# A change to a kernel

A Trainium2 kernel in raw Bass. Each change is traced through the code before it is run; then its result is given, and at the end why.

## The inputs

From the reference program:

~~~python
D_MODEL = 1024
BATCH = 1
SEQ = 256
DEPTH = 2
HEAD_DIM = 64
S5_WIDTH = D_MODEL // 4
S5_GROUP = 16
S5_GROUPS = S5_WIDTH // S5_GROUP
S5_STATE = 64
MOBA_WIDTH = 3 * D_MODEL // 8
MOBA_HEADS = MOBA_WIDTH // HEAD_DIM
GDN_WIDTH = 3 * D_MODEL // 8
GDN_HEADS = GDN_WIDTH // HEAD_DIM
MIX_WIDTH = S5_WIDTH + MOBA_WIDTH + GDN_WIDTH
IN_SIZES = (S5_WIDTH, MOBA_WIDTH, MOBA_WIDTH, MOBA_WIDTH,
            GDN_WIDTH, GDN_WIDTH, GDN_WIDTH, GDN_WIDTH, GDN_HEADS, GDN_HEADS)
IN_COLS = sum(IN_SIZES)
MOBA_BLOCK = 256
MOBA_TOPK = 3
MOBA_QBLOCK = 32
GDN_CHUNK = 64
CONV_WIDTH = 4
D_FF = 7 * D_MODEL // 2
N_EXPERTS = 8
TOP_K = 2
N_DENSE = (DEPTH + 1) // 2
N_MOE = DEPTH // 2
DEEPNORM_ALPHA = (2 * DEPTH) ** 0.25
DEEPNORM_BETA = (8 * DEPTH) ** -0.25
LN_EPS = 1e-5
RMS_EPS = 1e-6
kernel_name = "hymba_s5_moba_gdn_deepnorm_moe"
F32 = jnp.float32
~~~

The reference program's inputs, by name, type and shape:

~~~text
x: float32 [1, 256, 1024]
w_in: float32 [2, 1024, 2956]
w_out: float32 [2, 1024, 1024]
s5_lam_re: float32 [2, 16, 64]
s5_lam_im: float32 [2, 16, 64]
s5_log_dt: float32 [2, 16]
s5_b_re: float32 [2, 16, 64, 16]
s5_b_im: float32 [2, 16, 64, 16]
s5_c_re: float32 [2, 16, 16, 64]
s5_c_im: float32 [2, 16, 16, 64]
s5_d: float32 [2, 16, 16]
s5_glu_w: float32 [2, 256, 256]
s5_glu_b: float32 [2, 256]
gdn_conv_w: float32 [2, 4, 1152]
gdn_a_log: float32 [2, 6]
gdn_dt_bias: float32 [2, 6]
gdn_norm_w: float32 [2, 64]
ln1_g: float32 [2, 1024]
ln1_b: float32 [2, 1024]
ln2_g: float32 [2, 1024]
ln2_b: float32 [2, 1024]
ffn_w_gate: float32 [1, 1024, 3584]
ffn_w_up: float32 [1, 1024, 3584]
ffn_w_down: float32 [1, 3584, 1024]
moe_router: float32 [1, 1024, 8]
moe_w_gate: float32 [1, 8, 1024, 3584]
moe_w_up: float32 [1, 8, 1024, 3584]
moe_w_down: float32 [1, 8, 3584, 1024]
~~~

## The kernel

This version passes the check below. Parts that the changes do not touch are left out, as marked.

~~~python
from contextlib import ExitStack
import numpy as np
import concourse.bass as bass
from concourse import mybir
ALU = mybir.AluOpType
ACT = mybir.ActivationFunctionType
F32 = mybir.dt.float32
F32R = mybir.dt.float32r
I32 = mybir.dt.int32
AX_X = mybir.AxisListType.X
P = 128
D = 1024
T = 256
L = 2
NB = T // P
KT = D // P
S5W, MBW, GDW = 256, 384, 384
HD = 64
NH = 6
CH = 64
NC = T // CH
ST = 8
FF = 3584
FC = FF // 512
NE = 8
ALPHA = float((2 * L) ** 0.25)
SCALE = HD ** -0.5
NEG = -1.0e30
C_U, C_Q, C_K, C_V = 0, 256, 640, 1024
C_G, C_Z = 1408, 2560
IN_COLS = 2956
ZAB = IN_COLS - C_Z
WIN = [(0, 512), (512, 512), (1024, 384), (1408, 512), (1920, 512), (2432, 524)]
SLOT = KT * 524
SLOTS = 4
PIECE = 2048
RAWS, PARTS = 7, 3
SEQ = [(w, 0, p) for w in "GU" for p in range(2)]
# ... lines 39 to 41 left out
AT = {key: r for r, key in enumerate(SEQ)}
NP = len(SEQ)
# ... lines 44 to 46 left out
CO = {n: 128 * i for i, n in enumerate(_names)} | {n: 128 * len(_names) + 64 * i for i, n in enumerate(_halves)}
C_REV = 128 * len(_names) + 64 * len(_halves)
C_EPS6, C_EPS5, C_HPI, C_ONE = C_REV + 8, C_REV + 9, C_REV + 10, C_REV + 11
CW = C_REV + 12
# ... lines 51 to 55 left out
    def put(name, v):
        n = CH if name in _halves else P
        c[:, CO[name]:CO[name] + n] = v
# ... lines 59 to 78 left out
PO, PW = {}, 0
# ... lines 80 to 83 left out
A_XT, A_SLOTS = 0, KT * T
A_ZS = A_SLOTS + SLOTS * SLOT
A_ZF = A_ZS + 12544
A_PHASE = A_ZF + 9248
ARENA = A_PHASE + 2 * ST * T
A_RAW = A_SLOTS
A_XS = A_RAW + RAWS * PIECE
A_HI = A_XS + 2 * D * NB
A_LO = A_HI + PARTS * PIECE
A_HT = A_LO + PARTS * PIECE
A_SG = A_HT + 4096
A_H = A_SG + 1024
A_PK = A_H + 1024
assert A_H + 1024 <= A_PHASE
O_BP, O_CP, O_M, O_S = 0, 2304, 4352, 8448
O_PT = 0
O_DT, O_U, O_T, O_A, O_MM, O_LA = 0, 1536, 3072, 4608, 6144, 9216
O_SQ, O_RN, O_TG = 4608, 6144, 7680
O_SIG = 12032
O_QKV, O_Z = 0, 2304
O_UT, O_QKM, O_MV, O_CIN, O_Y, O_GW = 3072, 3584, 5120, 5888, 8224, 8736
O_KV, O_KG, O_KD, O_UP, O_WT, O_VP, O_O, O_ST = 3072, 4608, 5376, 6144, 6912, 7680, 8448, 3072
def build(nc, x_in, w_in, w_out, consts, params, s5_b, glu_w, ln, wg, wu, wd, mg, mu, md, out):
    ctx = ExitStack()
    with ctx:
        def sb(name, cols, dt=F32):
            return ctx.enter_context(nc.sbuf_tensor(name, [P, cols], dt))
        sems = {}
        def sem(name):
            sems[name] = ctx.enter_context(nc.semaphore(name))
            return sems[name]
        arena = sb("arena", ARENA)
        arena_at = nc.sbuf_base - 4 * ARENA
        def parts(name, at, cols):
            return nc.alloc_sbuf_tensor_at(name, [P, cols], F32R, offset=arena_at + 4 * at)
# ... lines 119 to 131 left out
        ps = ctx.enter_context(nc.psum_tensor("ps", [P, 8, 512], F32))
        def C(name, rows=slice(0, P)):
            return cst[rows, CO[name]:CO[name] + (CH if name in _halves else P)]
        ident = C("ident")
        def slot(s):
            return arena[:, A_SLOTS + s * SLOT:A_SLOTS + (s + 1) * SLOT]
        def zs(o, n):
            return arena[:, A_ZS + o:A_ZS + o + n]
        def zf(o, n):
            return arena[:, A_ZF + o:A_ZF + o + n]
# ... lines 142 to 160 left out
        def by_pair(o):
            return zs(o, 12 * CH).rearrange("p (i c) -> p i c", i=12)
        def kk_col(i):
            return P * (i % 4 if i < 6 else i % 2 if i < 8 else i - 8)
        def chunk_rows(c):
            return slice(CH * c, CH * (c + 1))
        tg, dt_, U, Tm, A = by_pair(O_TG), by_pair(O_DT), by_pair(O_U), by_pair(O_T), by_pair(O_A)
        M = [by_pair(O_MM), by_pair(O_MM + 1536)]
        LA = zs(O_LA, 24 * CH).rearrange("p (i w c) -> p i w c", i=12, w=2)
# ... lines 170 to 177 left out
        S = zf(O_ST, 384).rearrange("p (j e) -> p j e", j=3)
        osq = up
        raw = [arena[:, A_RAW + PIECE * i:A_RAW + PIECE * (i + 1)] for i in range(RAWS)]
        hi = [parts(f"hi{i}", A_HI + PIECE * i, PIECE) for i in range(PARTS)]
        lo = [parts(f"lo{i}", A_LO + PIECE * i, PIECE) for i in range(PARTS)]
        xs = [parts(f"xs{i}", A_XS + NB * D * i, NB * D) for i in range(2)]
        xs_x = [t[:, :].rearrange("p (k t) -> p k t", k=KT) for t in xs]
# ... lines 185 to 192 left out
        def sm(a, n):
            return small[:, a:a + n]
# ... lines 195 to 203 left out
        def by_bh(t):
            return t.rearrange("p (r j b) -> p b j r", r=2, j=3)
        slot_loaded = [sem(f"slot_loaded_{s}") for s in range(SLOTS)]
        raw_loaded = [sem(f"raw_loaded_{s}") for s in range(RAWS)]
        hi_ready, lo_ready, piece_used = sem("hi_ready"), sem("lo_ready"), sem("piece_used")
# ... lines 209 to 238 left out
        up_psum_, up_evac, w_psum, w_evac = (sem(n) for n in ("up_psum", "up_evac", "w_psum", "w_evac"))
        s_zero, ws_psum, qs_psum, vp_ready, su_psum, s_ready, qs_used = (
            sem(n) for n in ("s_zero", "ws_psum", "qs_psum", "vp_ready", "su_psum", "s_ready", "qs_used"))
        av_psum, o_ready, o_sq, o_ss, o_std, og_ready, zw_ready = (
            sem(n) for n in ("av_psum", "o_ready", "o_sq", "o_ss", "o_std", "og_ready", "zw_ready"))
        ot_psum, mix_ready = sem("ot_psum"), sem("mix_ready")
        res_psum, ln_var, ln_std = sem("res_psum"), sem("ln_var"), sem("ln_std")
        xs_hi, xs_lo = sem("xs_hi"), sem("xs_lo")
        gate_silu, h_ready, ht_psum, ht_hi, ht_lo, down_part = (
            sem(n) for n in ("gate_silu", "h_ready", "ht_psum", "ht_hi", "ht_lo", "down_part"))
        lg_psum, gate_exp_in, gate_exp, sel_ready, pos_psum, route_ready = (
            sem(n) for n in ("lg_psum", "gate_exp_in", "gate_exp", "sel_ready", "pos_psum", "route_ready"))
        pick_ready, pickt_psum, pickt_evac = (sem(n) for n in ("pick_ready", "pickt_psum", "pickt_evac"))
        xg_psum, xg_hi, xg_lo, ye_hi, ye_lo, sc_out, sc_added = (
            sem(n) for n in ("xg_psum", "xg_hi", "xg_lo", "ye_hi", "ye_lo", "scatter_psum", "scatter_added"))
        out_ready, out_stored = sem("out_ready"), sem("out_stored")
        dve_step, act_step, pool_step = sem("dve_step"), sem("act_step"), sem("pool_step")
        def at(i, each, n):
            return n if i is None else i * each + (each + n)
        def blocks_of(i):
            return NB if i is None else 1
        AFTER_H = [AT["G", 1, 0]] + [AT["D", j - 1, 0] for j in range(1, FC)]
        def h_bank(i, j):
            return 6 if i is not None else 4 if j else 0
        class Order:
            def __init__(self, eng, s):
                self.eng, self.s, self.n = eng, s, 0
            def __call__(self, ins):
                ins.then_inc(self.s, 1)
                self.n += 1
            def wait(self):
                if self.n:
                    self.eng.wait_ge(self.s, self.n)
            def then(self, ins):
                self(ins)
                self.wait()
        def in_chunk(l, c):
            c0, n = WIN[c]
            return w_in[l].rearrange("(k p) n -> p k n", p=P)[:, :, c0:c0 + n], KT * n
        def tall(w, j):
            return w.rearrange("(k p) n -> p k n", p=P)[:, 4 * j:4 * (j + 1), :]
        def piece(wg_, wu_, wd_, r):
            w, j, p = SEQ[r]
            if w == "D":
                return wd_.rearrange("(k p) n -> p k n", p=P)[:, 4 * j + 2 * p:4 * j + 2 * p + 2, :]
            return (wg_ if w == "G" else wu_).rearrange("(k p) f -> p k f", p=P)[:, 4 * p:4 * p + 4,
                                                                                 512 * j:512 * (j + 1)]
        def tiles_of(t, r):
            return t[:, 0:PIECE].rearrange("p (k n) -> p k n", k=2 if SEQ[r][0] == "D" else 4)
        def slot_wide(s, n=512):
            return slot(s)[:, 0:KT * n].rearrange("p (k n) -> p k n", k=KT)
        def slot_tall(s):
            return slot(s)[:, 0:4096].rearrange("p (k n) -> p k n", k=4)
        block = ctx.enter_context(nc.Block())
        @block.sync
        def _(sp):
            def load_mixer(l):
                for c in range(8):
                    if c >= SLOTS:
                        sp.wait_ge(proj_psum, 13 * l + (2, 4, 6, 8)[c - SLOTS])
                    elif l and c < 3:
                        sp.wait_ge(lo_ready, (NP - 4, NP - 2, NP)[c])
                    elif l:
                        sp.wait_ge(piece_used, AT["U", FC - 1, 1] + 1)
                    dst, src = (slot_wide(c % SLOTS, WIN[c][1]), in_chunk(l, c)[0]) if c < 6 else \
                        (slot_tall(c % SLOTS), tall(w_out[l], c - 6))
                    sp.dma_start(dst, src).then_inc(slot_loaded[c % SLOTS], 16)
            def first_pieces(l, *w):
                for r in range(RAWS):
                    if r < 4:
                        sp.wait_ge(proj_psum, 13 * l + (10, 10, 13, 13)[r])
                    elif r < 6:
                        sp.wait_ge(wo_used, l + 1)
                    else:
                        sp.wait_ge(res_psum, 4 * (l + 1))
                    sp.dma_start(tiles_of(raw[r], r), piece(*w, r)).then_inc(raw_loaded[r], 16)
            def expert_weights(e):
                return [w[0, bass.ds(e, 1)].rearrange("one a b -> (one a) b") for w in (mg, mu, md)]
            def next_piece(i, r, *w):
                if r != RAWS + 1:
                    sp.wait_ge(lo_ready, at(i, NP, r - RAWS + 1 + (r == RAWS)))
                sp.dma_start(tiles_of(raw[r % RAWS], r % NP), piece(*w, r % NP)).then_inc(raw_loaded[r % RAWS], 16)
            def stream(first):
                with sp.Fori(first, first + NE - 1) as i:
                    own, following = expert_weights(i - first), expert_weights(i - (first - 1))
                    for r in range(RAWS, NP + RAWS):
                        next_piece(i, r, *(own if r < NP else following))
                for r in range(RAWS, NP):
                    next_piece(first + NE - 1, r, *expert_weights(NE - 1))
            sp.dma_start(ident, consts[:, 0:P]).then_inc(ident_loaded, 16)
            sp.dma_start(x[:, 0, :], x_in[0, 0:P, :]).then_inc(x_loaded, 16)
            sp.dma_start(x[:, 1, :], x_in[0, P:T, :]).then_inc(x_loaded, 16)
# ... lines 331 to 384 left out
        def turn_forward(eng, step, t):
            tt = eng.tensor_tensor
            cs = cos_t[:, 4 * t:4 * t + 4, :].rearrange("p j t -> p (j t)")
            sn = sin_t[:, 4 * t:4 * t + 4, :].rearrange("p j t -> p (j t)")
            out_s = [states[r][:, 4 * t:4 * t + 4, :].rearrange("p j t -> p (j t)") for r in range(2)]
            step(tt(mt[0], mt[1], cs, ALU.mult))
            step.then(tt(mt[2], mt[3], sn, ALU.mult))
            step.then(tt(out_s[0], mt[0], mt[2], ALU.subtract))
            step(tt(mt[0], mt[3], cs, ALU.mult))
            step.then(tt(mt[2], mt[1], sn, ALU.mult))
            return tt(out_s[1], mt[0], mt[2], ALU.add)
        @block.gpsimd
        def _(pool):
# ... lines 398 to 404 left out
            for l in range(L):
                if l:
                    pool.wait_ge(piece_used, NP)
                    pool.dma_start(b_pad, s5_b[1]).then_inc(b_loaded, 16)
                    pool.dma_start(gw, glu_w[1]).then_inc(glu_loaded, 16)
# ... lines 410 to 436 left out
                for v in range(2, 6):
                    if v == 2:
                        pool.wait_ge(t_psum, 3 * (l + 1))
                        pool.wait_ge(u_ready, 3 * (l + 1))
                    if v > 2:
                        pool.wait_ge(a_psum, 15 * l + 3 * (v - 2))
                    pool.tensor_tensor(M[v % 2], LA[:, :, 1, :],
                                       C(f"lv{v}").unsqueeze(1).to_broadcast([P, 12, CH]), ALU.mult)\
                        .then_inc(m_ready, 1)
                pool.wait_ge(av_psum, NB * (l + 1))
                for r in range(PARTS):
                    pool.wait_ge(hi_ready, (0, NP)[l] + r + 1)
                    pool.tensor_tensor(lo[r][:, :], raw[r], hi[r][:, :].bitcast(F32), ALU.subtract).then_inc(lo_ready, 1)
                pool.wait_ge(x_ready, 2 * NB * l + NB)
                if l == 0:
                    pool.wait_ge(s5_params, 1)
                    phase_table(pool, step, 1)
                    pool.wait_ge(phase_ready, 2)
                pool.dma_start(lnrow, ln[2 * l + 1].partition_broadcast(P)).then_inc(ln_loaded, 16)
            pool.wait_ge(xt_psum, 20)
            pool.wait_ge(xs_lo, 4 + NB)
            pool.tensor_scalar(x, x, ALPHA, None, ALU.mult).then_inc(sc_added, 1)
        @block.scalar
        def _(act):
            af = nc.scalar.activation
            step = Order(act, act_step)
            def high_part(i, r):
                act.wait_ge(raw_loaded[r % RAWS], at(i, 16 * NP // RAWS, 16 * (r // RAWS + 1)))
                if i is not None or r >= PARTS:
                    act.wait_ge(piece_used, at(i, NP, r - PARTS + 1))
                af(hi[r % PARTS][:, :], raw[r % RAWS], ACT.Copy).then_inc(hi_ready, 1)
            def gathered(i):
                act.wait_ge(xg_psum, at(i, 2, 1))
                if i is None:
                    act.wait_ge(lg_psum, 1)
                else:
                    act.wait_ge(piece_used, at(i, NP, AT["U", FC - 1, 1] + 1))
                af(xg[0][:, :], ps[:, 2:4, :].rearrange("p a n -> p (a n)"), ACT.Copy).then_inc(xg_hi, 1)
            def channel_mixer(i, more):
                nb = blocks_of(i)
                hT = hT_d if i is None else hT_e
                for r in range(NP):
                    w, j, p = SEQ[r]
                    if r == NP - 1 and i is not None:
                        for c in range(2):
                            if c == 0:
                                act.wait_ge(down_part, i + 4)
                            else:
                                act.wait_ge(piece_used, at(i, NP, NP))
                            af(ye[0][:, 512 * c:512 * (c + 1)], ps[:, c, :], ACT.Copy).then_inc(ye_hi, 1)
                    if r + PARTS < NP:
                        high_part(i, r + PARTS)
                    elif more:
                        high_part(i + 1, r + PARTS - NP)
                    if (w, p) == ("G", 1):
                        act.wait_ge(piece_used, at(i, NP, r + 1))
                        if j:
                            act.wait_ge(h_ready, at(i, FC, j))
                        af(sg[:, 0:512 * nb], ps[:, 4:4 + nb, :].rearrange("p a n -> p (a n)"),
                           ACT.Silu).then_inc(gate_silu, 1)
                    if r in AFTER_H:
                        j = AFTER_H.index(r)
                        act.wait_ge(ht_psum, at(i, FC, j + 1))
                        src = ps[:, h_bank(i, j):h_bank(i, j) + nb, :].rearrange("p a n -> p (a n)")
                        af(hT[j % 2][0][:, :], src, ACT.Copy).then_inc(ht_hi, 1)
                    if i is not None and r == AT["G", 1, 1]:
                        act.wait_ge(pickt_psum, i + 1)
                        af(pickT[:, :], ps[:, 7, 0:T], ACT.Copy).then_inc(pickt_evac, 1)
                    if i is not None and r == AT["U", FC - 1, 1]:
                        gathered(i)
            for l in range(L):
                n_x = 2 * l
                for q in range(2):
                    act.wait_ge(xt_psum, 4 * n_x + q + 1)
                    af(xT[:, 2 * q:2 * q + 2, :], ps[:, q, :], ACT.Copy).then_inc(xt_act, 1)
                if l == 0:
                    act.wait_ge(par_loaded, 16)
# ... lines 514 to 520 left out
                def evac(n, *pairs):
                    act.wait_ge(proj_psum, 13 * l + n + 1)
                    for k, (dst, src) in enumerate(pairs):
                        ins = af(dst, src, ACT.Copy)
                        if k == len(pairs) - 1:
                            ins.then_inc(proj_evac, 1)
                        else:
                            step(ins)
# ... lines 529 to 550 left out
                for c in range(3):
                    if c == 2:
# ... lines 553 to 555 left out
                        for h in range(NH):
                            act.wait_ge(pt_psum, NH * l + h + 1)
                            af(pT[:, h, :], ps[:, (7, 0)[h % 2], 0:384], ACT.Copy).then_inc(pt_evac, 1)
                    act.wait_ge(conv_done, 2 * l + c + 1) if c < 2 else act.wait_ge(conv_v, l + 1)
                    af(qkv[:, 3 * c:3 * c + 3, :], qkv[:, 3 * c:3 * c + 3, :], ACT.Silu).then_inc(silu_done, 1)
# ... lines 561 to 580 left out
                act.wait_ge(gs_psum, l + 1)
                af(gsum, ps[:, 5, 0:48], ACT.Copy).then_inc(gs_evac, 1)
                act.wait_ge(gs_evac, l + 1)
                af(eg, gsum[:, 0:12], ACT.Exp).then_inc(gs_exp, 1)
# ... lines 585 to 591 left out
                for q, bank in enumerate((4, 5, 2)):
                    act.wait_ge(kv_psum, 3 * l + q + 1)
                    dst = zf(O_KV + 512 * q, 512)
                    af(dst, ps[:, bank, :], ACT.Copy).then_inc(kv_evac, 1)
                for n in range(15):
                    act.wait_ge(a_psum, 15 * l + n + 1)
                    g = n % 3
                    if n >= 3:
                        act.wait_ge(xy_psum, 15 * l + n - 2)
                    af(A[:, 4 * g:4 * g + 4, :], ps[:, (2, 5)[n % 2], 0:256].rearrange("p (i c) -> p i c", i=4), ACT.Copy)\
                        .then_inc(a_evac, 1)
                for c in range(2):
                    act.wait_ge(w_psum, 2 * l + c + 1)
                    af(w_by_chunk[:, c], ps[:, c, 0:384].rearrange("p (g s) -> p g s", g=6), ACT.Copy)\
                        .then_inc(w_evac, 1)
                for b in range(NB):
                    act.wait_ge(o_ready, NB * l + b + 1)
                    af(osq[:, b, :], o[:, b, :], ACT.Square).then_inc(o_sq, 1)
                    act.wait_ge(o_ss, NB * l + b + 1)
                    af(ss[:, 6 * b:6 * b + 6], ss[:, 6 * b:6 * b + 6], ACT.Sqrt, bias=cst[:, C_EPS6:C_EPS6 + 1],
                       scale=1.0 / HD).then_inc(o_std, 1)
                def norm(n):
                    for b in range(NB):
                        act.wait_ge(ln_var, NB * n + b + 1)
                        af(std[:, b:b + 1], mvar[:, 1:2], ACT.Sqrt, bias=cst[:, C_EPS5:C_EPS5 + 1])\
                            .then_inc(ln_std, 1)
                act.wait_ge(up_psum_, NB * (l + 1))
                for r in range(PARTS):
                    high_part(None if l == 0 else 0, r)
                norm(2 * l)
                if l == 0:
                    for q in range(4):
                        act.wait_ge(xt_psum, 4 * (n_x + 1) + q + 1)
                        af(xs_x[0][:, 2 * q:2 * q + 2, :], ps[:, (4, 3, 6, 7)[q], :], ACT.Copy).then_inc(xs_hi, 1)
                    channel_mixer(None, False)
                    norm(1)
            for b in range(NB):
                act.wait_ge(x_ready, 2 * NB + b + 1)
                af(xs[0][:, b * D:(b + 1) * D], x[:, b, :], ACT.Copy).then_inc(xs_hi, 1)
                for q in range(4 - 2 * b):
                    act.wait_ge(xt_psum, 12 + 4 * b + q + 1)
                    af(xT[:, 2 * q:2 * q + 2, b * P:(b + 1) * P],
                       ps[:, (4, 3, 6, 7)[q], :].rearrange("p (k t) -> p k t", k=2)[:, :, b * P:(b + 1) * P],
                       ACT.Copy).then_inc(xt_act, 1)
            act.wait_ge(gate_exp_in, 1)
            af(rt[:, 100:102], rt[:, 98:100], ACT.Exp).then_inc(gate_exp, 1)
# ... lines 638 to 653 left out
        def _(dve):
# ... lines 655 to 657 left out
            def pc(name, l, n):
                return par[:, PO[name] + l * n:PO[name] + (l + 1) * n]
            def s5_parameters():
                N = L * ST
# ... lines 662 to 756 left out
                                                    mt[2 * k][:, jj * T:(jj + 1) * T], 0.0, ALU.mult, ALU.add)
                        if (jj, k, t) == (3, 1, 0):
                            ins.then_inc(turned_back, 1)
                        else:
                            step(ins)
                if t:
                    step.wait()
                    turn_forward(v_, step, 1).then_inc(states_ready, 1)
                    dve.wait_ge(states_ready, l + 1)
            def norm(n, banks, sum_of):
                for b in range(NB):
                    dve.wait_ge(ln_loaded, 16 * (n + 1))
                    for c in range(2):
                        xc = x[:, b, 512 * c:512 * (c + 1)]
                        if banks is not None:
                            sum_of(2 * b + c)
                            step.then(stt(xc, xc, ALPHA, ps[:, banks[2 * b + c], :], ALU.mult, ALU.add))
                        step(v_.bn_stats(stats[:, 6 * c:6 * c + 6], xc))
                    step.wait()
                    if b:
                        dve.wait_ge(ln_std, NB * n + b)
                    v_.bn_aggr(mvar, stats).then_inc(ln_var, 1)
                    dve.wait_ge(ln_var, NB * n + b + 1)
                    step.then(stt(x[:, b, :], x[:, b, :], mvar[:, 0:1], lnrow[:, 0, :], ALU.subtract, ALU.mult))
                    dve.wait_ge(ln_std, NB * n + b + 1)
                    step.then(v_.reciprocal(rstd, std[:, b:b + 1]))
                    s_done = out_ready if n == 3 else x_ready
                    stt(x[:, b, :], x[:, b, :], rstd, lnrow[:, 1, :], ALU.mult, ALU.add).then_inc(s_done, 1)
                    dve.wait_ge(s_done, (0 if n == 3 else NB * n) + b + 1)
            def x_transposed(n, banks):
                for q in range(2, 4):
                    dve.wait_ge(xt_psum, 4 * n + q + 1)
                    v_.tensor_copy(xT[:, 2 * q:2 * q + 2, :], ps[:, banks[q], :]).then_inc(xt_dve, 1)
            def low_part(i, r):
                if i is None and r == PARTS:
                    dve.wait_ge(lo_ready, PARTS)
                dve.wait_ge(hi_ready, at(i, NP, r + 1))
                tt(lo[r % PARTS][:, :], raw[r % RAWS], hi[r % PARTS][:, :].bitcast(F32), ALU.subtract)\
                    .then_inc(lo_ready, 1)
            def pick_tokens(i):
                for b in range(NB):
                    where = pos[:, b, i:i + 1] if isinstance(i, int) else pos[:, b, bass.ds(i, 1)]
                    ts(pick[:, b, :], C("iota"), where, None, ALU.is_equal).then_inc(pick_ready, 1)
            def gathered(i):
                dve.wait_ge(xg_psum, at(i, 2, 2))
                bank = 6 if i is None else 2
                v_.tensor_copy(xg[1][:, :], ps[:, bank:bank + 2, :].rearrange("p a n -> p (a n)")).then_inc(xg_lo, 1)
            def channel_mixer(i, more):
                nb = blocks_of(i)
                hT = hT_d if i is None else hT_e
                def low_ahead(r):
                    if r + PARTS < NP:
                        low_part(i, r + PARTS)
                    elif more:
                        low_part(i + 1, r + PARTS - NP)
                for r in range(NP):
                    w, j, p = SEQ[r]
                    if (w, p) == ("U", 1):
                        dve.wait_ge(piece_used, at(i, NP, r + 1))
                        dve.wait_ge(gate_silu, at(i, FC, j + 1))
                        if j:
                            dve.wait_ge(ht_psum, at(i, FC, j))
                        tt(hh[:, 0:512 * nb], ps[:, 4 + nb:4 + 2 * nb, :].rearrange("p a n -> p (a n)"),
                           sg[:, 0:512 * nb], ALU.mult).then_inc(h_ready, 1)
                    if r == NP - 1 and i is not None:
                        for c in range(2):
                            dve.wait_ge(ye_hi, i * 2 + (c + 1))
                            half = slice(512 * c, 512 * (c + 1))
                            tt(ye[1][:, half], ps[:, c, :], ye[0][:, half].bitcast(F32), ALU.subtract)\
                                .then_inc(ye_lo, 1)
                        for k, bank in enumerate((2, 3, 7, 6)):
                            c, b = divmod(k, 2)
                            if k == 2:
                                low_ahead(r)
                            dve.wait_ge(sc_out, i * 4 + (k + 1))
                            xc = x[:, b, 512 * c:512 * (c + 1)]
                            stt(xc, ps[:, bank, :], comb[:, b, i:i + 1] if isinstance(i, int) else
                                comb[:, b, bass.ds(i, 1)], xc, ALU.mult, ALU.add).then_inc(sc_added, 1)
                        dve.wait_ge(sc_added, i * 4 + 5)
                    else:
                        low_ahead(r)
                    if r in AFTER_H:
                        j = AFTER_H.index(r)
                        dve.wait_ge(ht_hi, at(i, FC, j + 1))
                        src = ps[:, h_bank(i, j):h_bank(i, j) + nb, :].rearrange("p a n -> p (a n)")
                        tt(hT[j % 2][1][:, :], src, hT[j % 2][0][:, :].bitcast(F32), ALU.subtract)\
                            .then_inc(ht_lo, 1)
                    if i is not None and r == AT["G", 1, 1]:
                        dve.wait_ge(pickt_psum, i + 1)
                        pick_tokens(i + 1)
                    if i is not None and r == AT["D", FC - 2, 1]:
                        gathered(i)
            for l in range(L):
# ... lines 850 to 923 left out
                dve.wait_ge(gs_evac, l + 1)
                tt(ekl, gsum[:, 12:24], gsum[:, 0:12], ALU.subtract).then_inc(gs_dve, 1)
                idb = C("idc").unsqueeze(1).to_broadcast([P, 4, CH])
                dve.wait_ge(dt_exp, 2 * (l + 1))
# ... lines 928 to 941 left out
                for g in range(3):
                    ij = slice(4 * g, 4 * g + 4)
                    dve.wait_ge(m0_ready, 3 * l + g + 1)
                    tt(U[:, ij, :], idb, M[0][:, ij, :], ALU.subtract).then_inc(u_ready, 1)
                    dve.wait_ge(t_psum, 3 * l + g + 1)
                    tt(Tm[:, ij, :], idb, ps[:, (0, 6, 3)[g], 0:256].rearrange("p (i c) -> p i c", i=4),
                       ALU.subtract).then_inc(t_ready, 1)
                dve.wait_ge(kv_evac, 3 * (l + 1))
                dve.wait_ge(gs_exp, 3 * (l + 1))
# ... lines 951 to 961 left out
                for v in range(5):
                    for g in range(3):
# ... lines 964 to 970 left out
                        tt(U[:, i4, :], U[:, i4, :], ps[:, (4, 6, 7)[g], 0:256].rearrange("p (i c) -> p i c", i=4),
                           ALU.subtract).then_inc(xy_used, 1)
                for b in range(NB):
                    dve.wait_ge(up_psum_, NB * l + b + 1)
                    v_.tensor_copy(up[:, b, :], ps[:, (2, 5)[b], 0:384]).then_inc(up_evac, 1)
                def mixed(b):
                    dve.wait_ge(ot_psum, NB * l + b + 1)
                    v_.tensor_copy(xT[:, 5:8, b * P:(b + 1) * P],
                                   ps[:, 3 + b, 0:384].rearrange("p (j t) -> p j t", j=3)).then_inc(mix_ready, 1)
                for n in range(NC):
# ... lines 981 to 983 left out
                    dve.wait_ge(ws_psum, NC * l + n + 1)
                    tt(vp[rows, b, :], up[rows, b, :], ps[rows, 3, 0:384], ALU.subtract).then_inc(vp_ready, 1)
                    dve.wait_ge(qs_psum, NC * l + n + 1)
                    for r in range(2 if n < NC - 1 else 0):
# ... lines 988 to 998 left out
                        tt(S[hr, :, hr], S[hr, :, hr],
                           ps[hr, 6, 0:384].rearrange("p (j e) -> p j e", j=3)[:, :, hr], ALU.add)\
                            .then_inc(s_ready, 1)
                    if c:
                        dve.wait_ge(qs_used, NC * l + n + 1)
                        dve.wait_ge(av_psum, NB * l + b + 1)
                        tt(o[:, b, :], o[:, b, :], ps[:, 7, 0:384], ALU.add).then_inc(o_ready, 1)
                    if n < NC - 1:
                        dve.wait_ge(s_ready, 2 * ((NC - 1) * l + n + 1))
                    if n == NC - 1:
                        mixed(0)
                    if n < 2:
                        continue
                    b = n - 2
                    o3 = o[:, b, :].rearrange("p (h d) -> p h d", h=NH)
                    dve.wait_ge(o_sq, NB * l + b + 1)
                    v_.tensor_reduce(ss[:, 6 * b:6 * b + 6], osq[:, b, :].rearrange("p (h d) -> p h d", h=NH),
                                     AX_X, ALU.add).then_inc(o_ss, 1)
                    dve.wait_ge(o_std, NB * l + b + 1)
                    step.then(v_.reciprocal(rsum[:, 6 * b:6 * b + 6], ss[:, 6 * b:6 * b + 6]))
                    step.then(tt(o3, o3, rsum[:, 6 * b:6 * b + 6].unsqueeze(2).to_broadcast([P, NH, HD]), ALU.mult))
                    tt(o[:, b, :], o[:, b, :], zt[:, b, :], ALU.mult).then_inc(og_ready, 1)
                mixed(1)
                norm(2 * l, (0, 1, 2, 5), lambda q: dve.wait_ge(res_psum, 4 * l + q + 1))
                if l == 0:
                    for q in range(4):
                        dve.wait_ge(xs_hi, q + 1)
                        tt(xs_x[1][:, 2 * q:2 * q + 2, :], ps[:, (4, 3, 6, 7)[q], :].rearrange("p (k t) -> p k t", k=2),
                           xs_x[0][:, 2 * q:2 * q + 2, :].bitcast(F32), ALU.subtract).then_inc(xs_lo, 1)
                    channel_mixer(None, False)
                    norm(1, (0, 1, 2, 3), lambda q: dve.wait_ge(down_part, q + 1) if q < 3 else
                         dve.wait_ge(piece_used, NP))
            for q in range(2, 4):
                dve.wait_ge(xt_psum, 16 + q + 1)
                v_.tensor_copy(xT[:, 2 * q:2 * q + 2, P:T],
                               ps[:, (4, 3, 6, 7)[q], :].rearrange("p (k t) -> p k t", k=2)[:, :, P:T])\
                    .then_inc(xt_dve, 1)
            for b in range(NB):
                dve.wait_ge(xs_hi, 4 + b + 1)
                tt(xs[1][:, b * D:(b + 1) * D], x[:, b, :], xs[0][:, b * D:(b + 1) * D].bitcast(F32),
                   ALU.subtract).then_inc(xs_lo, 1)
            def r8(a, n=16):
                return rt[:, a:a + n].rearrange("p (b e) -> p b e", b=2)
# ... lines 1042 to 1045 left out
            def b8(a):
                return a.unsqueeze(2).to_broadcast([P, 2, NE])
            dve.wait_ge(lg_psum, 1)
            step.then(v_.tensor_copy(lg, ps[:, 0, 0:16].rearrange("p (b e) -> p b e", b=2)))
            def first_max(src, m, one_hot):
                step.then(v_.tensor_reduce(m, src, AX_X, ALU.max))
                step.then(tt(t8, src, b8(m), ALU.is_equal))
                step.then(tt(t8, t8, rev, ALU.mult))
                step.then(v_.tensor_reduce(g1, t8, AX_X, ALU.max))
                step.then(tt(one_hot, rev, b8(g1), ALU.is_equal))
            first_max(lg, m1, oh1)
            step.then(stt(l2, oh1, NEG, lg, ALU.mult, ALU.add))
            first_max(l2, m2, oh2)
            tt(dif, m2, m1, ALU.subtract).then_inc(gate_exp_in, 1)
            tt(sel_, oh1, oh2, ALU.add).then_inc(sel_ready, 1)
            dve.wait_ge(gate_exp, 1)
# ... lines 1062 to 1072 left out
            step.then(stt(t8, ps[:, 1, 0:16].rearrange("p (b e) -> p b e", b=2), 1000.0, sel_, ALU.add, ALU.mult))
            step(ts(pos[:, :, 0:NE], t8, -1000.0, None, ALU.add))
            step(ts(pos[:, :, NE:2 * NE], t8, -1000.0 - P, None, ALU.add))
            step.then(v_.tensor_reduce(m1[:, 0:1], ps[:, 1, 16:24], AX_X, ALU.max))
            v_.tensor_copy(count_i[:, 0:1], m1[:, 0:1]).then_inc(route_ready, 1)
            dve.wait_ge(route_ready, 1)
            pick_tokens(0)
            gathered(None)
            dve.wait_ge(sc_added, 1)
            dve.wait_ge(lo_ready, NP + PARTS)
            with dve.Fori(0, NE - 1) as i:
                channel_mixer(i, True)
            channel_mixer(NE - 1, False)
            most = dve.value_load(count_i[0:1, 0:1], min_val=0, max_val=T)
            with dve.If(most > P):
                for r in range(PARTS):
                    low_part(NE, r)
                with dve.Fori(NE, 2 * NE - 1) as i:
                    channel_mixer(i, True)
# ... lines 1092 to 1094 left out
        def _(pe):
            mm, tr = nc.tensor.matmul, nc.tensor.transpose
            def chunk(l, c):
                pe.wait_ge(slot_loaded[c % SLOTS], 16 * (2 * l + c // SLOTS + 1))
            def transpose_x(n, banks, blocks=range(NB)):
                for b in blocks:
                    if n:
                        pe.wait_ge(x_ready, NB * (n - 1) + b + 1)
                    for k in range(KT):
                        c0 = (k % 2) * T + b * P
                        ins = tr(ps[:, banks[k // 2], c0:c0 + P], x[:, b, k * P:(k + 1) * P], ident)
                        if (b or n == 3) and k % 2:
                            ins.then_inc(xt_psum, 1)
                if n in (0, 2):
                    pe.wait_ge(xt_act, n + 2)
                    pe.wait_ge(xt_dve, n + 2)
            def features(bank, col, w, c0, last=None):
                for k in range(KT):
                    ins = mm(ps[:, bank, col:col + T], w[:, k, c0:c0 + P], xT[:, k, :], start=(k == 0),
                             stop=(k == KT - 1))
                return ins
            def tokens(bank, n, w, c0, b):
                for k in range(KT):
                    ins = mm(ps[:, bank, 0:n], xT[:, k, b * P:(b + 1) * P], w[:, k, c0:c0 + n], start=(k == 0),
                             stop=(k == KT - 1))
                return ins
            PRODUCTS = ((0, hi), (1, hi), (0, lo))
            def gather(i, part):
                if part == 0:
                    pe.wait_ge(pick_ready, at(i, 2, 2))
# ... lines 1125 to 1131 left out
                        ins = mm(ps[:, bank + k // 4, (k % 4) * P:(k % 4 + 1) * P],
                                 xs[part][:, b * D + k * P:b * D + (k + 1) * P], pick[:, b, :],
                                 start=(b == 0), stop=(b == NB - 1))
                ins.then_inc(xg_psum, 1)
            def channel_mixer(i):
                nb = blocks_of(i)
                hT = hT_d if i is None else hT_e
                tok = xs if i is None else xg
                nt = T if i is None else P
                for r in range(NP):
                    w, j, p = SEQ[r]
                    pe.wait_ge(lo_ready, at(i, NP, r + 1))
                    if (w, p) == ("G", 0):
                        if j == 0:
                            if i is None:
                                pe.wait_ge(xs_lo, 4)
                            else:
                                pe.wait_ge(xg_hi, i + 1)
                                pe.wait_ge(xg_lo, i + 1)
                        elif i is None and j > 1:
                            pe.wait_ge(ht_lo, j)
                        if j or i is not None:
                            pe.wait_ge(gate_silu, at(i, FC, j))
                    if (w, p) == ("U", 0) and (j or i is not None):
                        pe.wait_ge(h_ready, at(i, FC, j))
                    if (w, p) == ("D", 0):
                        pe.wait_ge(ht_lo, at(i, FC, j + 1))
                    if w != "D":
                        bank = 4 if w == "G" else 4 + nb
                        for b in range(nb):
                            for k in range(4):
                                kk = 4 * p + k
                                for n, (a, part) in enumerate(PRODUCTS):
                                    ins = mm(ps[:, bank + b, :], tok[a][:, kk * nt + b * P:kk * nt + (b + 1) * P],
                                             tiles_of(part[r % PARTS], r)[:, k, :], start=(kk == 0 and n == 0),
                                             stop=(kk == KT - 1 and n == 2))
                    else:
                        for b in range(nb):
                            for c in range(2):
                                for q in range(2):
                                    h0 = 512 * b + P * (2 * p + q)
                                    for n, (a, part) in enumerate(PRODUCTS):
                                        ins = mm(ps[:, 2 * b + c, :], hT[j % 2][a][:, h0:h0 + P],
                                                 tiles_of(part[r % PARTS], r)[:, q, 512 * c:512 * (c + 1)],
                                                 start=(j == 0 and p == 0 and q == 0 and n == 0),
                                                 stop=(j == FC - 1 and p == 1 and q == 1 and n == 2))
                                if j == FC - 1 and p == 1 and (b, c) != (nb - 1, 1):
                                    ins.then_inc(down_part, 1)
                    ins.then_inc(piece_used, 1)
                    if r in AFTER_H:
                        j = AFTER_H.index(r)
                        pe.wait_ge(h_ready, at(i, FC, j + 1))
                        if i is not None:
                            if j == 0:
                                pe.wait_ge(sc_added, i * 4 + 1)
                            pe.wait_ge(ht_lo, at(i, FC, j))
                        for b in range(nb):
                            for q in range(4):
# ... lines 1190 to 1206 left out
                pe.wait_ge(xg_lo, i + 2)
                pe.wait_ge(ht_lo, at(i, FC, FC))
                for k, bank in enumerate((2, 3, 7, 6)):
                    c, b = divmod(k, 2)
# ... lines 1211 to 1230 left out
                def s5_in(t):
                    re, im = ((6, 0), (6, 2))[t]
                    for r, bank in ((0, re), (1, im)):
                        for jj in range(4):
                            ins = mm(ps[:, bank + jj // 2, (jj % 2) * T:(jj % 2 + 1) * T], b_pad[:, 4 * t + jj, r, :],
                                     uT[:, t, :], start=True, stop=True)
                    ins.then_inc(bu_psum, 1)
# ... lines 1238 to 1415 left out
                def project(k, bank_at, first, final):
                    b, c = divmod(bank_at, 2)
                    return mm(ps[:, (0, 1, 2, 5)[bank_at], :], xT[:, k, b * P:(b + 1) * P],
                              wo[k // 4][:, k % 4, 512 * c:512 * (c + 1)], start=first, stop=final)
# ... lines 1420 to 1499 left out
def tiles(a):
    return np.moveaxis(a.reshape(*a.shape[:-1], a.shape[-1] // P, P), -1, 0)
def kernel(x, w_in, w_out, s5_lam_re, s5_lam_im, s5_log_dt, s5_b_re, s5_b_im, s5_c_re, s5_c_im, s5_d, s5_glu_w,
# ... lines 1503 to 1510 left out
    G, N, Q = 16, 64, 16
# ... lines 1512 to 1540 left out
    for name in order:
        a = np.ascontiguousarray(arr[name])
        sent[f"in_{name}"] = a
        args.append(nc.dram_tensor(f"in_{name}", a.shape, mybir.dt.from_np(a.dtype), kind="ExternalInput").ap())
    out = nc.dram_tensor("out_0", (1, T, D), F32, kind="ExternalOutput").ap()
# ... lines 1546 to 1549 left out
~~~

## The check

Each version is built for the chip and then run in the instruction-level simulator with its race detector on. The run must end, and the outputs must be finite and agree with the reference within bounds. A version can fail by a data race, a semaphore race, a deadlock, NaN or inf, wrong values, a read of memory that it has not written, or a refusal by the build. The simulator fills memory that was never written with NaN and refuses most reads of bytes that still belong to an earlier tile.

## Change 1, to the kernel above

~~~diff
--- before.py
+++ after.py
@@ -97,7 +97,7 @@
 assert A_H + 1024 <= A_PHASE
 O_BP, O_CP, O_M, O_S = 0, 2304, 4352, 8448
 O_PT = 0
-O_DT, O_U, O_T, O_A, O_MM, O_LA = 0, 1536, 3072, 4608, 6144, 9216
+O_LA, O_U, O_DT, O_T, O_A, O_MM = 0, 1536, 2304, 3072, 4608, 6144
 O_SQ, O_RN, O_TG = 4608, 6144, 7680
 O_SIG = 12032
 O_QKV, O_Z = 0, 2304
@@ -255,6 +255,8 @@
         dve_step, act_step, pool_step = sem("dve_step"), sem("act_step"), sem("pool_step")
         def at(i, each, n):
             return n if i is None else i * each + (each + n)
+        def by_block(q):
+            return ps[:, (4, 3, 0, 1)[q], :].rearrange("p (k t) -> p k t", k=4)
         def blocks_of(i):
             return NB if i is None else 1
         AFTER_H = [AT["G", 1, 0]] + [AT["D", j - 1, 0] for j in range(1, FC)]
@@ -443,10 +445,6 @@
                     pool.tensor_tensor(M[v % 2], LA[:, :, 1, :],
                                        C(f"lv{v}").unsqueeze(1).to_broadcast([P, 12, CH]), ALU.mult)\
                         .then_inc(m_ready, 1)
-                pool.wait_ge(av_psum, NB * (l + 1))
-                for r in range(PARTS):
-                    pool.wait_ge(hi_ready, (0, NP)[l] + r + 1)
-                    pool.tensor_tensor(lo[r][:, :], raw[r], hi[r][:, :].bitcast(F32), ALU.subtract).then_inc(lo_ready, 1)
                 pool.wait_ge(x_ready, 2 * NB * l + NB)
                 if l == 0:
                     pool.wait_ge(s5_params, 1)
@@ -604,25 +602,29 @@
                     act.wait_ge(w_psum, 2 * l + c + 1)
                     af(w_by_chunk[:, c], ps[:, c, 0:384].rearrange("p (g s) -> p g s", g=6), ACT.Copy)\
                         .then_inc(w_evac, 1)
+                act.wait_ge(up_psum_, NB * (l + 1))
+                for r in range(PARTS):
+                    high_part(None if l == 0 else 0, r)
                 for b in range(NB):
                     act.wait_ge(o_ready, NB * l + b + 1)
                     af(osq[:, b, :], o[:, b, :], ACT.Square).then_inc(o_sq, 1)
                     act.wait_ge(o_ss, NB * l + b + 1)
                     af(ss[:, 6 * b:6 * b + 6], ss[:, 6 * b:6 * b + 6], ACT.Sqrt, bias=cst[:, C_EPS6:C_EPS6 + 1],
                        scale=1.0 / HD).then_inc(o_std, 1)
-                def norm(n):
-                    for b in range(NB):
+                def norm(n, blocks=range(NB)):
+                    for b in blocks:
                         act.wait_ge(ln_var, NB * n + b + 1)
                         af(std[:, b:b + 1], mvar[:, 1:2], ACT.Sqrt, bias=cst[:, C_EPS5:C_EPS5 + 1])\
                             .then_inc(ln_std, 1)
-                act.wait_ge(up_psum_, NB * (l + 1))
-                for r in range(PARTS):
-                    high_part(None if l == 0 else 0, r)
-                norm(2 * l)
-                if l == 0:
+                if l:
+                    norm(2 * l)
+                else:
                     for q in range(4):
+                        b, k = q // 2, q % 2 * 4
+                        if q % 2 == 0:
+                            norm(0, (b,))
                         act.wait_ge(xt_psum, 4 * (n_x + 1) + q + 1)
-                        af(xs_x[0][:, 2 * q:2 * q + 2, :], ps[:, (4, 3, 6, 7)[q], :], ACT.Copy).then_inc(xs_hi, 1)
+                        af(xs_x[0][:, k:k + 4, b * P:(b + 1) * P], by_block(q), ACT.Copy).then_inc(xs_hi, 1)
                     channel_mixer(None, False)
                     norm(1)
             for b in range(NB):
@@ -763,7 +765,7 @@
                     step.wait()
                     turn_forward(v_, step, 1).then_inc(states_ready, 1)
                     dve.wait_ge(states_ready, l + 1)
-            def norm(n, banks, sum_of):
+            def norm(n, banks, sum_of, between=None):
                 for b in range(NB):
                     dve.wait_ge(ln_loaded, 16 * (n + 1))
                     for c in range(2):
@@ -772,6 +774,8 @@
                             sum_of(2 * b + c)
                             step.then(stt(xc, xc, ALPHA, ps[:, banks[2 * b + c], :], ALU.mult, ALU.add))
                         step(v_.bn_stats(stats[:, 6 * c:6 * c + 6], xc))
+                    if b and between is not None:
+                        between()
                     step.wait()
                     if b:
                         dve.wait_ge(ln_std, NB * n + b)
@@ -788,8 +792,6 @@
                     dve.wait_ge(xt_psum, 4 * n + q + 1)
                     v_.tensor_copy(xT[:, 2 * q:2 * q + 2, :], ps[:, banks[q], :]).then_inc(xt_dve, 1)
             def low_part(i, r):
-                if i is None and r == PARTS:
-                    dve.wait_ge(lo_ready, PARTS)
                 dve.wait_ge(hi_ready, at(i, NP, r + 1))
                 tt(lo[r % PARTS][:, :], raw[r % RAWS], hi[r % PARTS][:, :].bitcast(F32), ALU.subtract)\
                     .then_inc(lo_ready, 1)
@@ -1005,6 +1007,8 @@
                         tt(o[:, b, :], o[:, b, :], ps[:, 7, 0:384], ALU.add).then_inc(o_ready, 1)
                     if n < NC - 1:
                         dve.wait_ge(s_ready, 2 * ((NC - 1) * l + n + 1))
+                    if n < 2:
+                        low_part(None if l == 0 else 0, n)
                     if n == NC - 1:
                         mixed(0)
                     if n < 2:
@@ -1018,13 +1022,18 @@
                     step.then(v_.reciprocal(rsum[:, 6 * b:6 * b + 6], ss[:, 6 * b:6 * b + 6]))
                     step.then(tt(o3, o3, rsum[:, 6 * b:6 * b + 6].unsqueeze(2).to_broadcast([P, NH, HD]), ALU.mult))
                     tt(o[:, b, :], o[:, b, :], zt[:, b, :], ALU.mult).then_inc(og_ready, 1)
+                low_part(None if l == 0 else 0, 2)
                 mixed(1)
-                norm(2 * l, (0, 1, 2, 5), lambda q: dve.wait_ge(res_psum, 4 * l + q + 1))
+                def xs_low(b):
+                    for q in (2 * b, 2 * b + 1):
+                        part = slice(q % 2 * 4, q % 2 * 4 + 4)
+                        dve.wait_ge(xs_hi, q + 1)
+                        tt(xs_x[1][:, part, b * P:(b + 1) * P], by_block(q),
+                           xs_x[0][:, part, b * P:(b + 1) * P].bitcast(F32), ALU.subtract).then_inc(xs_lo, 1)
+                norm(2 * l, (0, 1, 2, 5), lambda q: dve.wait_ge(res_psum, 4 * l + q + 1),
+                     (lambda: xs_low(0)) if l == 0 else None)
                 if l == 0:
-                    for q in range(4):
-                        dve.wait_ge(xs_hi, q + 1)
-                        tt(xs_x[1][:, 2 * q:2 * q + 2, :], ps[:, (4, 3, 6, 7)[q], :].rearrange("p (k t) -> p k t", k=2),
-                           xs_x[0][:, 2 * q:2 * q + 2, :].bitcast(F32), ALU.subtract).then_inc(xs_lo, 1)
+                    xs_low(1)
                     channel_mixer(None, False)
                     norm(1, (0, 1, 2, 3), lambda q: dve.wait_ge(down_part, q + 1) if q < 3 else
                          dve.wait_ge(piece_used, NP))
@@ -1079,7 +1088,6 @@
             pick_tokens(0)
             gathered(None)
             dve.wait_ge(sc_added, 1)
-            dve.wait_ge(lo_ready, NP + PARTS)
             with dve.Fori(0, NE - 1) as i:
                 channel_mixer(i, True)
             channel_mixer(NE - 1, False)
@@ -1101,9 +1109,13 @@
                     if n:
                         pe.wait_ge(x_ready, NB * (n - 1) + b + 1)
                     for k in range(KT):
-                        c0 = (k % 2) * T + b * P
-                        ins = tr(ps[:, banks[k // 2], c0:c0 + P], x[:, b, k * P:(k + 1) * P], ident)
-                        if (b or n == 3) and k % 2:
+                        if n == 1:
+                            dst = by_block(2 * b + k // 4)[:, k % 4, :]
+                        else:
+                            c0 = (k % 2) * T + b * P
+                            dst = ps[:, banks[k // 2], c0:c0 + P]
+                        ins = tr(dst, x[:, b, k * P:(k + 1) * P], ident)
+                        if k % 4 == 3 if n == 1 else (b or n == 3) and k % 2:
                             ins.then_inc(xt_psum, 1)
                 if n in (0, 2):
                     pe.wait_ge(xt_act, n + 2)
@@ -1138,12 +1150,36 @@
                 hT = hT_d if i is None else hT_e
                 tok = xs if i is None else xg
                 nt = T if i is None else P
+                def inward(r, b):
+                    w, j, p = SEQ[r]
+                    for k in range(4):
+                        kk = 4 * p + k
+                        for n, (a, part) in enumerate(PRODUCTS):
+                            ins = mm(ps[:, (4 if w == "G" else 4 + nb) + b, :],
+                                     tok[a][:, kk * nt + b * P:kk * nt + (b + 1) * P],
+                                     tiles_of(part[r % PARTS], r)[:, k, :], start=(kk == 0 and n == 0),
+                                     stop=(kk == KT - 1 and n == 2))
+                    return ins
+                def outward(r, b, c):
+                    w, j, p = SEQ[r]
+                    for q in range(2):
+                        h0 = 512 * b + P * (2 * p + q)
+                        for n, (a, part) in enumerate(PRODUCTS):
+                            ins = mm(ps[:, 2 * b + c, :], hT[j % 2][a][:, h0:h0 + P],
+                                     tiles_of(part[r % PARTS], r)[:, q, 512 * c:512 * (c + 1)],
+                                     start=(j == 0 and p == 0 and q == 0 and n == 0),
+                                     stop=(j == FC - 1 and p == 1 and q == 1 and n == 2))
+                    return ins
                 for r in range(NP):
                     w, j, p = SEQ[r]
                     pe.wait_ge(lo_ready, at(i, NP, r + 1))
                     if (w, p) == ("G", 0):
                         if j == 0:
                             if i is None:
+                                pe.wait_ge(xs_lo, 2)
+                                for first in range(PARTS):
+                                    pe.wait_ge(lo_ready, first + 1)
+                                    inward(first, 0)
                                 pe.wait_ge(xs_lo, 4)
                             else:
                                 pe.wait_ge(xg_hi, i + 1)
@@ -1157,26 +1193,29 @@
                     if (w, p) == ("D", 0):
                         pe.wait_ge(ht_lo, at(i, FC, j + 1))
                     if w != "D":
-                        bank = 4 if w == "G" else 4 + nb
                         for b in range(nb):
-                            for k in range(4):
-                                kk = 4 * p + k
-                                for n, (a, part) in enumerate(PRODUCTS):
-                                    ins = mm(ps[:, bank + b, :], tok[a][:, kk * nt + b * P:kk * nt + (b + 1) * P],
-                                             tiles_of(part[r % PARTS], r)[:, k, :], start=(kk == 0 and n == 0),
-                                             stop=(kk == KT - 1 and n == 2))
+                            if i is not None or r >= PARTS or b:
+                                ins = inward(r, b)
+                    elif i is None and r == NP - 2:
+                        ins = None
+                    elif i is None and r == NP - 1:
+                        for b in range(nb):
+                            for c in range(2):
+                                ins = outward(r - 1, b, c)
+                            if b:
+                                ins.then_inc(piece_used, 1)
+                            for c in range(2):
+                                ins = outward(r, b, c)
+                                if (b, c) != (nb - 1, 1):
+                                    ins.then_inc(down_part, 1)
                     else:
                         for b in range(nb):
                             for c in range(2):
-                                for q in range(2):
-                                    h0 = 512 * b + P * (2 * p + q)
-                                    for n, (a, part) in enumerate(PRODUCTS):
-                                        ins = mm(ps[:, 2 * b + c, :], hT[j % 2][a][:, h0:h0 + P],
-                                                 tiles_of(part[r % PARTS], r)[:, q, 512 * c:512 * (c + 1)],
-                                                 start=(j == 0 and p == 0 and q == 0 and n == 0),
-                                                 stop=(j == FC - 1 and p == 1 and q == 1 and n == 2))
+                                ins = outward(r, b, c)
                                 if j == FC - 1 and p == 1 and (b, c) != (nb - 1, 1):
                                     ins.then_inc(down_part, 1)
+                    if ins is None:
+                        continue
                     ins.then_inc(piece_used, 1)
                     if r in AFTER_H:
                         j = AFTER_H.index(r)
~~~

### Trace

1. Hunks in order.
   - The zs offsets change: LA 9216→0, DT 0→2304, U stays at 1536, and T, A and MM stay.
   - `by_block(q)` views banks 4, 3, 0, 1 as four 128-column groups.
   - Pool loses its `lo` loop and its `av_psum` wait.
   - ACT: `high_part` 0..2 moves ahead of the o squares, and `norm` takes blocks. For l=0 it alternates with the `xs_hi` copies per token block.
   - DVE: `norm` gains `between`, two `lo_ready` waits go, `low_part` runs at n=0, at n=1 and after the loop, and `xs_low(b)` replaces the four-quarter loop.
   - PE: transposes with n=1 go through `by_block`. `inward`/`outward` replace the inline loops. Block 0 of pieces 0..2 runs early in the dense mixer, and the last two D pieces are merged.

2. Arena map relative to zs. A_ZS = A_SLOTS+16768.
   - raw ends at A_SLOTS+14336, which is zs −2432. xs[0] is −2432..−384 and xs[1] is −384..1664.
   - hi[0..2] are 1664..3712, 3712..5760 and 5760..7808.
   - lo[0] is 7808..9856 and lo[1] is 9856..11904. lo[2] is 11904..12544 of zs, then zf 0..1408.
   - A pair buffer has 768 columns: LA 0..1536, U 1536..2304, DT 2304..3072, T 3072..3840, A 4608..5376, M 6144..6912 and 7680..8448. None of these overlap.

3. Does an early lo write hit live data? The old LA (9216..10752) lay inside lo[0]/lo[1], which is why Pool waited for `av_psum`. The new LA lies below hi and lo altogether. M[1] lies partly in lo[0], but its a-matmuls precede `up_psum_`. ACT's `act.wait_ge(up_psum_, NB * (l + 1))` precedes `hi_ready`, which `low_part` waits on. lo[2] reaches zf 0..1408 (the qkv area) and needs the old gate. `low_part(..., 2)` stands after n=3, where DVE has passed `dve.wait_ge(av_psum, NB * l + b + 1)` with b=1, the same count that Pool awaited.

4. LA against xs[1] (zs up to 1664). Could xs be written while LA is still read? `xs_low(0)` runs after `sum_of(3)`, that is `res_psum` 4, long after `av_psum`. Closed.

5. DT now lies in hi[0] (1664..3712). Its readers form LA, and M0 is formed from LA. U comes from `M[0]` through `m0_ready`, and up comes from U, so the M0 product is finished by `up_psum_`. The writer of DT, the LA product's lines and any late DT reader are left out. DT also moves from the pT/b_pad columns to the c_pad columns (if O_CP is in zs), and the wait before its write is not printed either. The verdict cannot rest on these.

6. Is hi early for other readers? The gate `up_psum_` is unchanged, and ACT has passed `w_psum` for both c. Only the program position moved. The raw loads behind it wait for `proj_psum` 10, 10, 13, and none of the printed waits on that path needs an o step. DVE at n=0 waits for `hi_ready` 1. ACT reaches it after `w_evac` and `up_psum_`, neither of which needs a loop step n that DVE withholds. PE's projection order is left out, but no printed line ties it to the loop.

7. `lo_ready` counts. At l=0 `low_part(None, r)` waits `hi_ready` r+1. At l=1 `low_part(0, r)` waits NP+r+1, as Pool's `(0, NP)[l] + r + 1` did. All increments are now DVE's, in order, so the removed waits `lo_ready >= PARTS` and `NP + PARTS` had ordered only Pool's share. For reuse of lo, `high_part(0, r)` waits `piece_used` NP+r−2, that is NP−2, NP−1, NP, so the earlier readers are finished.

8. ACT/DVE/PE cycle in norm 0.
   - DVE finishes block 0 and raises `x_ready` 1, after `ln_std` 1 from ACT's `norm(0,(0,))`.
   - PE transposes block 0 and increments at k=3 and k=7: `xt_psum` 5, 6.
   - ACT q=0,1 waits 5 and 6 and raises `xs_hi` 1, 2.
   - DVE, after block 1's bn_stats, waits 1 and 2 and raises `xs_lo` 1, 2. It then runs bn_aggr (`ln_var` 2), ACT's Sqrt raises `ln_std` 2, and `x_ready` 2 follows.
   - PE block 1 gives `xt_psum` 7, 8, then `xs_hi` 3, 4 and `xs_lo` 3, 4.
   No wait looks backwards, and n=1 still totals four increments, so later counts hold.

9. xs[0] overlaps slot 3, which holds wo[1] (A_SLOTS+12576..16672). Can block 0's `xs_hi` overwrite weights that block 1's projection still reads? The copy waits for `xt_psum` 5. The Trainium skill's TensorE page states that matmuls start and complete in program order, so projections issued before the transposes are finished. Besides, the DVE side writes only after `res_psum` 4. The PE call order is in left-out, unchanged lines.

10. PSUM banks.
    - Block 0 uses 4 and 3, which `mixed(1)` and `mixed(0)` last read before norm.
    - Block 1 uses 0 and 1, read by DVE in norm block 0, before `x_ready` 2. Norm block 1 reads 2 and 5.
    - Early `inward(0..2, 0)` writes bank 4 (G, p=0 and 1) and bank 6 (U, p=0) after `xs_lo` 2, so both readers of bank 4 are past.
    - Bank 5 is written after `xs_lo` 4, following norm.
    The PSUM page's bank-by-engine collision rule is therefore met by semaphores.

11. Accumulation. Bank 4 gets start at piece 0 and stop at piece 1. Bank 6 starts at piece 2 and continues at piece 3 (`r >= PARTS`, so b=0 is run). Banks 5 and 7 start later in their own banks. No start clears another open group. Only tokens 0..127 are read early, and q=0,1 wrote k 0..7 of them: `[k:k+4, b*P:(b+1)*P]` matches `kk * nt + b * P`.

12. The merged tail. r=NP−2 passes its `lo_ready` and `ht_lo` waits and then continues without an increment. r=NP−1 does block 0, raising `down_part` 1 and 2. Block 1's outward(NP−2) follows and raises `piece_used` to NP−1, then comes `down_part` 3, then `piece_used` NP. Does PE need a piece that waits for the deferred increment? `high_part(NP-1)` waits for NP−3, reached by r=NP−4. Piece NP−2's hi/lo are not reused before `piece_used` NP−2..NP, which layer 1's `high_part` awaits. Neither r is in AFTER_H, since its last entry is D, FC−2.

13. New operands: DVE subtracts one PSUM and one SBUF input into F32R. ACT copies [128,4,128] from PSUM to F32R, and shapes agree. Pool gains no PSUM access. `ins` is defined at r=0..2 through b=1.

14. Weighing: every printed count and bank closes. The riskiest printed access is the early lo[0]/lo[1] write, closed by `up_psum_` ahead of `hi_ready` and by LA leaving 9216. The chief remaining doubt is DT's new columns against an unseen write gate, where a data race would be the failure. The forecast is a pass.

Verdict before the run: it passes the check (chance of passing: 77 in 100).

### Result

The version passed the check. It also gave the right result on a Trainium2 chip.

## Why change 1 passed

A near version failed with a data race:

~~~text
PsumBankConflict: PSUM bank conflict (core 0): PE WRITE(ps) and the earlier DVE READ(ps) both use PSUM bank 6, partitions 0-31, and nothing orders them: the earlier instruction is DVE instruction #362 and engine PE is only synchronized with DVE instructions through #361.
Prior Instruction I-3380 : DVE TensorTensor wait:S[xs_hi]>=3 out=[dt.float32r@xs1_56_set+128:[[2048, 128], [256, 4], [1, 128]]] in=[dt.float32@ps_set+3072:[[4096, 128], [1, 512]], dt.float32@xs0_55_set+128:[[2048, 128], [256, 4], [1, 128]]] op=AluOpType.subtract  update:S[xs_lo]++1
[cut]
~~~

From that version to this one:

~~~diff
--- before.py
+++ after.py
@@ -257,5 +257,5 @@
             return n if i is None else i * each + (each + n)
         def by_block(q):
-            return ps[:, (4, 3, 6, 7)[q], :].rearrange("p (k t) -> p k t", k=4)
+            return ps[:, (4, 3, 0, 1)[q], :].rearrange("p (k t) -> p k t", k=4)
         def blocks_of(i):
             return NB if i is None else 1
~~~

The change starts block 0 of pieces 0..2 early. After `pe.wait_ge(xs_lo, 2)`, `inward(first, 0)` writes bank 4 for the two G pieces and bank 4 + nb = 6 for the first U piece. At that point DVE may still run `xs_low(1)`, which reads `by_block(2)` and `by_block(3)`.

The version holds because of `(4, 3, 0, 1)[q]`. The late reads fall in banks 0 and 1, and the early matmuls touch only 4 and 6. Bank 4 was block 0's, and both its readers are finished at `xs_lo` 2. Before block 1's transposes write banks 0 and 1, PE waits for `x_ready` 2, after norm block 0 has read them. D matmuls reach them only after `xs_lo` 4.

The near version had `(4, 3, 6, 7)[q]`. Its message names the DVE subtract waiting `xs_hi>=3`, with input at `ps_set+3072` = 6 × 512: q = 2, bank 6. PE is ordered only through DVE #361, one instruction short of #362: `x_ready` 2, which PE awaits for block 1's transposes, is raised just before `xs_low(1)`, and neither it nor the earlier `xs_lo` 2 covers the third subtract. The PE write is likely `inward(2, 0)`; its line is cut. That PE and DVE may not share a bank and quadrant unordered is stated by the message and the Trainium skill's PSUM page.

The trace in hindsight. The forecast was right. Step 10 decided it: early writes in "bank 4" and "bank 6", block 1's reads in "0 and 1", with the bank 4 readers past at `xs_lo` 2. Step 14 ranked the early `lo` write as riskiest instead; the near run points to the bank choice.



Step 5 (DT's new columns), the call order in step 9, and step 3's a-matmul order and values of b and c rested on left-out lines. The pass finds no fault there in the simulator, and the chip gave a right result; it does not show which unseen lines do the ordering.

To carry over. When PE is let start after only part of another engine's PSUM reads, list the banks of the remaining reads and of every matmul issued before the wait that covers those reads, and check that they are disjoint.
